# A change to a kernel

A Trainium2 kernel in raw Bass. Each change is traced through the code before it is run; then its result is given, and at the end why.

## The inputs

From the reference program:

~~~python
D_MODEL = 1024
BATCH = 1
SEQ = 128
DEPTH = 2
DEC_BATCH = 1
DEC_SEQ = 512
PAST_LEN = 128
GRID_W = 64
HEAD_DIM = 64
N_HEADS = 8
N_KV_HEADS = 2
ATTN_WIDTH = N_HEADS * HEAD_DIM
KV_WIDTH = N_KV_HEADS * HEAD_DIM
POOL_WIDTH = D_MODEL - ATTN_WIDTH
POOL_WINDOWS = (2, 4, 8, 16)
N_POOL_GROUPS = 4
POOL_GROUP_DIM = POOL_WIDTH // N_POOL_GROUPS
IN_WIDTH = ATTN_WIDTH + 2 * KV_WIDTH + POOL_WIDTH
D_FF = 2816
CONV_WIDTH = 3
Q_BLOCK = 128
ROPE_THETA = 10000.0
EPS = 1e-6
N_MOD = 6
kernel_name = 'hybrid_attn_pool_diffusion_trunk'
_drawn_inputs = setup_inputs
def setup_inputs(seed: int = 0) -> dict:
    key = jax.random.key(seed)
    ks = jax.random.split(key, 24)
    nrm = jax.random.normal
    f32 = jnp.float32
    d = D_MODEL
    return {
        'x_prompt': nrm(ks[0], (BATCH, SEQ, d), f32),
        'x_sample': nrm(ks[1], (DEC_BATCH, DEC_SEQ, d), f32),
        'cache_k': nrm(ks[2], (DEC_BATCH, DEPTH, PAST_LEN, N_KV_HEADS, HEAD_DIM), f32),
        'cache_v': nrm(ks[3], (DEC_BATCH, DEPTH, PAST_LEN, N_KV_HEADS, HEAD_DIM), f32),
        'c': nrm(ks[4], (DEC_BATCH, d), f32),
        'c_ctx': nrm(ks[5], (d,), f32),
        'w_mod': nrm(ks[6], (DEPTH, d, N_MOD * d), f32) * (0.5 * d ** -0.5),
        'b_mod': nrm(ks[7], (DEPTH, N_MOD * d), f32) * 0.01,
        'norm1_g': 1.0 + 0.05 * nrm(ks[8], (DEPTH, d), f32),
        'w_in': nrm(ks[9], (DEPTH, d, IN_WIDTH), f32) * d ** -0.5,
        'q_norm_g': 1.0 + 0.05 * nrm(ks[10], (DEPTH, HEAD_DIM), f32),
        'k_norm_g': 1.0 + 0.05 * nrm(ks[11], (DEPTH, HEAD_DIM), f32),
        'w_pool': nrm(ks[12], (DEPTH, N_POOL_GROUPS, POOL_GROUP_DIM, POOL_GROUP_DIM), f32) * POOL_GROUP_DIM ** -0.5,
        'pool_scale': 1.0 + 0.05 * nrm(ks[13], (DEPTH, POOL_WIDTH), f32),
        'w_out': nrm(ks[14], (DEPTH, d, d), f32) * d ** -0.5,
        'norm2_g': 1.0 + 0.05 * nrm(ks[15], (DEPTH, d), f32),
        'w_up': nrm(ks[16], (DEPTH, d, 2 * D_FF), f32) * d ** -0.5,
        'conv_w': nrm(ks[17], (DEPTH, CONV_WIDTH, 2 * D_FF), f32) * CONV_WIDTH ** -0.5,
        'conv_b': nrm(ks[18], (DEPTH, 2 * D_FF), f32) * 0.01,
        'w_down': nrm(ks[19], (DEPTH, D_FF, d), f32) * D_FF ** -0.5,
        'final_norm_g': 1.0 + 0.05 * nrm(ks[20], (d,), f32),
    }
def setup_inputs(seed=0):
    import zlib
    import numpy as np
    out = dict(_drawn_inputs(seed))
    spreads = {}
    factors = {'cache_k': 8.0,
     'cache_v': 6.665,
     'b_mod': 3.696,
     'q_norm_g': 8.0,
     'pool_scale': 3.926,
     'conv_b': 8.0}
    for name, (base, spread) in spreads.items():
        noise = np.random.default_rng([zlib.crc32(name.encode()), seed]).standard_normal(out[name].shape)
        drawn = base * np.exp(spread * noise) if base else spread * noise
        out[name] = __import__('jax').numpy.asarray(drawn.astype(out[name].dtype))
    for name, factor in factors.items():
        out[name] = (out[name] * factor).astype(out[name].dtype)
    return out
~~~

## The kernel

This version passes the check below. Parts that the changes do not touch are left out, as marked.

~~~python
from contextlib import ExitStack
import numpy as np
import concourse.bass as bass
from concourse import mybir
F32 = mybir.dt.float32
F32R = mybir.dt.float32r
ALU = mybir.AluOpType
ACT = mybir.ActivationFunctionType
AX_X = mybir.AxisListType.X
P = 128
HALF = P // 2
QUAD = 32
# ... lines 13 to 15 left out
WINDOWS = (2, 4, 8, 16)
PAD = max(WINDOWS) // 2
def ds(start, size):
    return bass.ds(start, size)
def shape_constants(n_prompt, n_sample, head_dim):
    ident = np.eye(P, dtype=np.float32)
    block = np.kron(np.eye(P // head_dim), np.ones((head_dim, head_dim))).astype(np.float32)
    ones = np.ones((P, P), np.float32)
    quarter = head_dim // 4
    inv = (np.float32(ROPE_THETA) ** (-np.arange(quarter, dtype=np.float32) / np.float32(quarter))).astype(np.float32)
    t = np.arange(n_sample)
    where = np.stack([t // GRID_W, t % GRID_W]).astype(np.float32)
    d = np.arange(P) % head_dim
    axis, second, freq = d // (2 * quarter), (d // quarter) % 2, d % quarter
    angle = (where[axis] * inv[freq][:, None]).astype(np.float32)
    sign = np.where(second == 1, 1.0, -1.0)[:, None]
    edges = np.ones((len(WINDOWS), 2, 2, PAD), np.float32)
    for g, w in enumerate(WINDOWS):
        for s, n in enumerate((n_prompt, n_sample)):
# ... lines 35 to 43 stand in the diff
    DEPTH, D, IN_WIDTH = w_in.shape
    TP, TS = x_prompt.shape[1], x_sample.shape[1]
    T = TP + TS
    HALF_T = T // 2
# ... lines 48 to 50 left out
    NPOOL = w_pool.shape[1]
    AW = D - NPOOL * P
# ... lines 53 to 55 left out
    NK = D // P
    NT = T // P
# ... lines 58 to 61 left out
    N_MOD = 6
# ... lines 63 to 80 left out
    THIRD = [t + 2 for L in range(DEPTH) for t in (tile_in(L), tile_up(L, 0))]
# ... lines 82 to 84 left out
    with ExitStack() as ctx:
        def sb(name, shape, dt=F32, at=ctx):
            return at.enter_context(nc.sbuf_tensor(name, shape, dt))
        def sem(name):
            return ctx.enter_context(nc.semaphore(name))
        x = sb("x", [P, NK, T])
        w_raw = sb("w_raw", [P, 2, FG, P])
        w_hi = sb("w_hi", [P, 2, FG, P], F32R)
# ... lines 93 to 103 stand in the diff
        cond = sb("cond", [P, 2, NK])
        eps = sb("eps", [P, 2])
        wp = sb("wp", [P, NPOOL, P])
        past = sb("past", [P, 2, P])
# ... lines 108 to 112 left out
        prob = [sq[:, 0, :], sq[:, 1, :], v_feat[:, :]]
        small = sb("small", [P, 3, 4])
        rtok = sb("rtok", [P, NT])
        rq = sb("rq", [P, 2, NQ * NT * 2])
        cond_cols = mod_acc[:, 0, 0:NK * QUAD].rearrange("p (k r) -> p k r", k=NK)
        first_rows = mod_acc[:, 1, 0:512]
        with ExitStack() as inputs:
            in_hi = sb("in_hi", [P, NK, T], F32R, at=inputs)
            in_lo = sb("in_lo", [P, NK, T], F32R, at=inputs)
            with ExitStack() as own:
                xin = sb("xin", [P, NT, D], at=own)
                rows = sb("rows", [P, DEPTH, 3, P], at=own)
                cond_rows = sb("cond_rows", [2 * NK, P], at=own)
                N_FIRST = 6
                w_first = sb("w_first", [P, N_FIRST, 2 * D], at=own)
# ... lines 128 to 154 left out
        pair = [ctx.enter_context(nc.psum_tensor(f"pair{i}", [P, 2 * 512], F32)) for i in range(4)]
        LIN0 = 512 - HALF_T
        lin = [pair[i][:, LIN0:LIN0 + T] for i in range(4)]
        MODP = 832
        V_BMOD, V_CONVB, V_N1, V_N2, V_PS, V_QG, V_KG = (0, 0), (0, 48), (0, 92), (0, 100), (0, 108), (0, 112), (0, 113)
# ... lines 160 to 163 left out
        def v(L, place, i, n=1):
            return vec[:, L, place[0], ds(place[1] + i, n)]
        s_const, s_rows, s_x = sem("const_loaded"), sem("rows_loaded"), [sem(f"x_loaded{b}") for b in range(5)]
        s_crow = sem("cond_rows_loaded")
        s_vec_t, s_vec = sem("vec_transposed"), sem("vec_ready")
        s_cond, s_eps = sem("cond_ready"), sem("eps_ready")
        s_xt, s_xe, s_xe_dve = sem("x_transposed"), sem("x_evacuated"), sem("x_evacuated_by_vector")
        s_c32, s_c32z = sem("cond_columns_ready"), sem("cond_columns_cleared")
        s_frow, s_ft = sem("first_rows_copied"), sem("first_transposed")
        s_xhat = sem("x_scaled")
        s_raw = [sem(f"w_loaded{i}") for i in range(2)]
        s_whi, s_wlo = sem("w_hi_ready"), sem("w_lo_ready")
        s_lin, s_free = sem("lin_done"), sem("lin_free")
        s_gain, s_mfirst = sem("gain_ready"), sem("first_used")
# ... lines 178 to 183 stand in the diff
        s_qsq, s_qst, s_qsd, s_qrs = sem("qk_squared"), sem("qk_stat"), sem("qk_std"), sem("qk_rstd_ready")
        s_nrq, s_kn, s_shuf = sem("rq_negated"), sem("key_normed"), sem("qk_shuffled")
        s_rp, s_qk = sem("rope_part"), sem("qk_ready")
        s_vf, s_vt, s_val, s_pkt, s_pk = sem("v_copied"), sem("v_transposed"), sem("values_ready"), sem("past_transposed"), sem("past_key_ready")
        s_kt, s_kout = sem("new_key_transposed"), sem("new_key_copied")
        s_past, s_wp = sem("past_loaded"), sem("w_pool_loaded")
        s_out = sem("outputs_written")
        s_upad, s_u, s_tree, s_tstep, s_pooled = sem("pads_cleared"), sem("u_ready"), sem("window_sums"), sem("tree_step"), sem("pooled")
        s_pm, s_phi, s_plo = sem("pool_mixed"), sem("pool_hi"), sem("pool_lo")
        s_qs_hi, s_qs, s_ks_hi, s_ks = sem("query_hi"), sem("query_split"), sem("key_hi"), sem("keys_split")
        s_first, s_const0 = [sem(f"first_loaded{i}") for i in range(8)], sem("ident_loaded")
        s_s, s_max, s_neg, s_exp, s_rec, s_prob = sem("scores_done"), sem("max_ready"), sem("neg_max_ready"), sem("exp_done"), sem("reciprocal_ready"), sem("prob_ready")
        s_pt, s_pte, s_o, s_ohi, s_olo = sem("prob_transposed"), sem("prob_t_ready"), sem("head_done"), sem("o_hi"), sem("o_lo")
        s_ctr, s_tap, s_silu = sem("conv_centre"), sem("conv_tap"), sem("silu_ready")
        s_act, s_ahi, s_alo = sem("act_ready"), sem("act_hi_ready"), sem("act_lo_ready")
        s_y, s_yt, s_ye, s_yn = sem("y_gained"), sem("y_transposed"), sem("y_copied"), sem("y_normed")
# ... lines 200 to 204 left out
        def unit(C, k):
            return (C - 2) * NK + k
# ... lines 207 to 224 left out
        def _(sp):
# ... lines 226 to 229 left out
            def load_mod(C, k, s):
                if C is None:
                    return
                if not isinstance(k, int) or unit(C, k) >= 2:
                    sp.wait_ge(s_macc, 2 * k + (2 * unit(C, 0) - 2))
                L, ch = C // N_MOD, C % N_MOD
                sp.dma_start(mod_raw[:, s, :], w_mod[L, ds(k * P, P), ch * D:(ch + 1) * D]).then_inc(s_mraw[s], 16)
            def load_first(k):
                if k >= N_FIRST:
                    sp.wait_ge(s_mfirst, k - N_FIRST + 1)
                sp.dma_start(w_first[:, k % N_FIRST, :], w_mod[0, k * P:(k + 1) * P, 0:2 * D]).then_inc(s_first[k], 16)
            def load_in(L, n):
                load_w(tile_in(L) + n, n % 2, w_in_v[L][:, :, IN_COLUMN[n]:IN_COLUMN[n] + P], NK)
# ... lines 243 to 246 left out
            sp.dma_start(ident, consts[:, 0:P]).then_inc(s_const0, 16)
            for b in range(NT):
                src = x_prompt[0] if b == 0 else x_sample[0, (b - 1) * P:b * P, :]
# ... lines 250 to 258 stand in the diff
            for s in range(2):
                load_mod(2, s, s)
            for L in range(DEPTH):
# ... lines 262 to 267 left out
                for n in range(N_IN):
                    if n + 4 < N_IN:
                        load_in(L, n + 4)
# ... lines 271 to 298 left out
                for g in range(NG):
                    A, B, C = mlp_chunks(L, g)
# ... lines 301 to 335 left out
            sp.wait_ge(s_out, 16 * (NT + 2 * DEPTH))
        @block.gpsimd
        def _(pool):
# ... lines 339 to 344 left out
            def add_squares(i, m):
# ... lines 346 to 350 left out
                pool.tensor_tensor(ssum[:, :], ssum[:, :], sq_slot(m), ALU.add).then_inc(s_ss, 1)
# ... lines 352 to 354 left out
            for L in range(DEPTH):
# ... lines 356 to 368 left out
                for g in range(NPOOL):
                    pool.wait_ge(s_u, 2 * (L * NPOOL + g + 1))
                    src, lo, hi = u[:, g, :], 0, U_W
                    for r in range(g + 1):
# ... lines 373 to 375 left out
                        if r == 0 and L * NPOOL + g > 0:
                            pool.wait_ge(s_pooled, L * NPOOL + g)
                        if r > 0:
                            pool.wait_ge(s_tstep, done)
                        pool.tensor_tensor(dst[:, lo:hi], src[:, lo - left:hi - left], src[:, lo + right:hi + right],
                                           ALU.add).then_inc(s_tstep, 1)
# ... lines 382 to 388 left out
                for e in range(NE):
# ... lines 390 to 397 left out
                    pool.tensor_tensor(tgt, tgt, rope[:, 1, :], ALU.add).then_inc(s_qk, 1)
# ... lines 399 to 418 left out
        def _(act_e):
            def hi(n, s, nk):
# ... lines 421 to 423 left out
                act_e.activation(w_hi[:, s, 0:nk, :], w_raw[:, s, 0:nk, :], ACT.Copy).then_inc(s_whi, 1)
            def slot_loads(n, s):
                return n // 2 + 1 if isinstance(n, int) else (n - s) // 2 + 1
            def hi_third(n, nk, w):
                act_e.wait_ge(s_raw[0], 16 * slot_loads(n, 0))
                act_e.activation(w[:, 0:nk, :], w_raw[:, 0, 0:nk, :], ACT.Copy).then_inc(s_whi, 1)
            def hi_at(base, i, s, nk):
                act_e.wait_ge(s_raw[s], 16 * (i + (base // 2 + 1)))
                act_e.wait_ge(s_lin, 2 * i + (base + s - 1))
                act_e.activation(w_hi[:, s, 0:nk, :], w_raw[:, s, 0:nk, :], ACT.Copy).then_inc(s_whi, 1)
# ... lines 434 to 440 left out
            def std(i):
                act_e.wait_ge(s_stat, i)
                act_e.activation(rtok[:, :], pair[3][:, 0:NT], ACT.Sqrt, bias=eps[:, 0:1], scale=1.0 / D).then_inc(s_sd, 1)
            def norm(i, L, which):
                std(i)
                act_e.wait_ge(s_mod, L * N_MOD + 3 * which + 1)
                for k in range(NK):
                    for ci, a, b in SEG:
                        act_e.wait_ge(s_nt, 2 * (i * NK + k) + 1 + ci)
                        act_e.activation(in_hi[:, k, a:b], norm_t[:, k % 2, a:b], ACT.Identity,
                                         bias=mod[:, L, 3 * which, ci, k:k + 1]).then_inc(s_hhi, 1)
            for src, at, n, t in ((b_mod, 0, 48, 0), (conv_b, 48, 44, 0), (norm1_g, 92, NK, 0), (norm2_g, 100, NK, 0),
                                  (pool_scale, 108, NPOOL, 0)):
# ... lines 454 to 456 left out
            act_e.activation(cond_cols[:, :, 0:2], pair[2][0:P, 0:2 * NK].rearrange("p (c k) -> p k c", c=2),
                             ACT.Silu).then_inc(s_c32, 1)
            act_e.activation(cond[:, :, :].rearrange("p a b -> p (a b)"), pair[2][0:P, 0:2 * NK], ACT.Silu).then_inc(s_cond, 1)
# ... lines 460 to 462 left out
                                    src.rearrange("l (r c) -> r l c", r=1)).then_inc(s_rows, 16)
            for tap, (t, at) in enumerate(V_TAP):
                act_e.dma_start(rows[at:at + 2 * NF, :, t, :],
# ... lines 466 to 471 stand in the diff
                    act_e.wait_ge(s_xsq, b - 1)
                act_e.activation(mod_raw[:, b % 2, :], xin[:, b, :],
                                 ACT.Square, accum_out=rtok[:, b:b + 1]).then_inc(s_xsq, 1)
            act_e.wait_ge(s_eps, 2)
            act_e.wait_ge(s_xsq, NT)
            act_e.activation(rtok[:, :], rtok[:, :], ACT.Sqrt, bias=eps[:, 0:1], scale=1.0 / D).then_inc(s_sd, 1)
            for k in range(0, NK, 2):
                act_e.wait_ge(s_xt, k + 1)
                act_e.activation(x[:, k, :], pair[2][:, 0:T], ACT.Copy).then_inc(s_xe, 1)
            for L in range(DEPTH):
                act_e.wait_ge(s_vec_t, L + 2)
                for t in range(3):
                    ins = act_e.activation(vec[:, L, t, 0:N_ROWS[t]], pair[2][:, t * P:t * P + N_ROWS[t]], ACT.Copy)
                ins.then_inc(s_vec, 1)
            hi(0, 0, NK)
            act_e.wait_ge(s_mfirst, NK)
            act_e.activation(first_rows, pair[0][:, 0:512], ACT.Copy).then_inc(s_frow, 1)
            hi(1, 1, NK)
            act_e.wait_ge(s_gain, 1)
            act_e.wait_ge(s_mod, 2)
            for k in range(NK):
                act_e.wait_ge(s_xhat, k + 1)
                for ci, a, b in SEG:
                    act_e.activation(in_hi[:, k, a:b], xhat[:, k, a:b], ACT.Identity,
                                     scale=gain[:, 0, 0, ci, k:k + 1],
                                     bias=mod[:, 0, 0, ci, k:k + 1]).then_inc(s_hhi, 1)
            for L in range(DEPTH):
# ... lines 499 to 501 left out
                def k_std():
                    act_e.wait_ge(s_qst, L * NE + 1)
                    act_e.activation(k_rstd[:, :], lin[3], ACT.Sqrt, bias=eps[:, 0:1], scale=1.0 / HD).then_inc(s_qsd, 1)
# ... lines 505 to 508 left out
                def q_hi(e):
                    act_e.wait_ge(s_qk, L * NE + e + 1)
                    for i in range(2):
                        a = i * HALF
                        act_e.activation(q_st[a:a + HALF, 2 * (e - 1) + i, :], qk[a:a + HALF, e % 3, :],
                                         ACT.Copy).then_inc(s_qs_hi, 1)
                for n in range(N_IN):
# ... lines 516 to 518 left out
                    if e is not None:
# ... lines 520 to 529 left out
                        if e == 0:
                            act_e.activation(qk[:, 0, :], lin[n % 2], ACT.Copy).then_inc(s_free, 1)
                        else:
                            act_e.activation(qk[:, e % 3, :], lin[n % 2], ACT.Copy, scale=v(L, V_QG, 0)).then_inc(s_free, 1)
                    elif n == IN_V:
                        act_e.activation(v_feat[:, :], lin[n % 2], ACT.Copy).then_inc(s_free, 1)
# ... lines 536 to 539 left out
                    if n == IN_Q + 1:
# ... lines 541 to 544 left out
                        act_e.activation(val[:, :, :], pair[2][:, 0:T].rearrange("p (t c) -> p t c", t=NT),
                                         ACT.Copy).then_inc(s_val, 1)
                        act_e.activation(keys[:, TP:TP + PAST], pair[2][:, T:T + P], ACT.Copy).then_inc(s_pk, 1)
                        act_e.wait_ge(s_val, L + 1)
# ... lines 549 to 551 left out
                        for g in range(KV // HD):
                            for a in (g * HALF, (1 - g) * HALF):
                                act_e.activation(k_hi[a:a + HALF, g, :], keys[g * HALF:(g + 1) * HALF, :],
                                                 ACT.Copy).then_inc(s_ks_hi, 1)
                    if n == IN_Q + 2:
                        act_e.wait_ge(s_kt, L + 1)
                        act_e.activation(k_out[:, :], pair[2][:, T:T + P], ACT.Copy).then_inc(s_kout, 1)
# ... lines 559 to 563 left out
                for g in range(NPOOL):
                    act_e.wait_ge(s_pm, L * NPOOL + g + 1)
# ... lines 566 to 570 left out
                for i in range(NU + 4):
                    if i < NU:
# ... lines 573 to 579 left out
                        act_e.activation(prob[i % 3][:, 0:nkeys], lin[i % 2][:, 0:nkeys], ACT.Exp,
                                         bias=small[:, i % 3, 0:1], scale=rq_of(0, i),
                                         accum_out=small[:, i % 3, 1:2]).then_inc(s_exp, 1)
                    if 2 <= i < NU + 2:
# ... lines 584 to 588 left out
                        act_e.activation(prob_place[j % 4][:, 0:nkeys], pair[2][:, 0:nkeys], ACT.Copy).then_inc(s_pte, 1)
                    if i >= 4 and (i - 3) % NH == 0:
# ... lines 591 to 593 left out
                        act_e.activation(in_hi[:, 0:NQ, b * P:(b + 1) * P], o_bank(pos), ACT.Copy).then_inc(s_ohi, 1)
# ... lines 595 to 648 left out
        def _(dve):
            def y_copy(m):
                dve.wait_ge(s_yt, m + 1)
                dve.tensor_copy(yout[:, :, m * P:(m + 1) * P],
                                pair[2 + m % 2][:, 0:T].rearrange("p (t c) -> p t c", t=NT)).then_inc(s_ye, 1)
# ... lines 654 to 668 left out
            def mod_unit(C, k, s, conds=(0, 1)):
                if C is None:
                    return
                half = k // 2 if isinstance(k, int) else (k - s) // 2
                mod_unit_at(C, k, s, half, isinstance(k, int) and k == 0, conds)
            def mod_unit_at(C, k, s, half, first, conds=(0, 1)):
                if C is None:
# ... lines 676 to 682 stand in the diff
                                          ALU.mult).then_inc(s_macc, 1)
                    else:
                        dve.wait_ge(s_macc, 2 * k + (2 * unit(C, 0) + ci - 1))
# ... lines 686 to 707 stand in the diff
                    for ci in range(2):
                        ins = dve.scalar_tensor_tensor(out=gain[:, L, ch // 3, ci, :], in0=mod[:, L, ch, ci, :],
                                                       scalar=1.0, in1=v(L, (V_N1, V_N2)[ch // 3], 0, NK),
                                                       op0=ALU.add, op1=ALU.mult)
                    ins.then_inc(s_gain, 1)
            def norm(i, L, which):
                dve.wait_ge(s_sd, i + 1)
                dve.reciprocal(rtok[:, :], rtok[:, :]).then_inc(s_rstd, 1)
                dve.wait_ge(s_bc, i + 1)
                dve.wait_ge(s_gain, 2 * L + which + 1)
                for k in range(NK + 1):
                    if k < NK:
                        for ci, a, b in SEG:
                            if k >= 2:
                                dve.wait_ge(s_h, 2 * (i * NK + k - 2) + 1 + ci)
                            dve.scalar_tensor_tensor(out=norm_t[:, k % 2, a:b], in0=x[:, k, a:b],
                                                     scalar=gain[:, L, which, ci, k:k + 1], in1=lin[3][:, a:b],
                                                     op0=ALU.mult, op1=ALU.mult).then_inc(s_nt, 1)
                    if k > 0:
                        for ci, a, b in SEG:
                            dve.wait_ge(s_hhi, 2 * (i * NK + k - 1) + 1 + ci)
                            dve.scalar_tensor_tensor(out=in_lo[:, k - 1, a:b], in0=norm_t[:, (k - 1) % 2, a:b],
                                                     scalar=mod[:, L, 3 * which, ci, k - 1:k],
                                                     in1=in_hi[:, k - 1, a:b].bitcast(F32),
                                                     op0=ALU.add, op1=ALU.subtract).then_inc(s_h, 1)
            def residual(N, s, L, ch, m):
                dve.wait_ge(s_lin, N + 1)
                for ci, a, b in SEG:
                    ins = dve.scalar_tensor_tensor(out=x[:, m, a:b], in0=lin[s][:, a:b],
                                                   scalar=mod[:, L, ch, ci, m:m + 1], in1=x[:, m, a:b],
                                                   op0=ALU.mult, op1=ALU.add)
                ins.then_inc(s_xupd, 1)
            for k in range(1, NK, 2):
                dve.wait_ge(s_xt, k + 1)
                dve.tensor_copy(x[:, k, :], pair[3][:, 0:T]).then_inc(s_xe_dve, 1)
                if k == 3:
                    dve.wait_ge(s_sd, 1)
                    dve.reciprocal(rtok[:, :], rtok[:, :]).then_inc(s_rstd, 1)
            dve.wait_ge(s_bc, 1)
            for k in range(NK):
                if k % 2 == 0:
                    dve.wait_ge(s_xe, k // 2 + 1)
                else:
                    dve.wait_ge(s_xe_dve, k // 2 + 1)
                dve.tensor_tensor(xhat[:, k, :], x[:, k, :], lin[3], ALU.mult).then_inc(s_xhat, 1)
            dve.wait_ge(s_vec, 1)
            lo(0, 0, NK)
            for C in range(2):
                mod_finish(C)
            lo(1, 1, NK)
            dve.wait_ge(s_gain, 1)
            dve.wait_ge(s_mod, 2)
            for k in range(NK):
# ... lines 761 to 763 left out
                for ci, a, b in SEG:
                    dve.tensor_scalar(sq[:, k % 2, a:b], xhat[:, k, a:b], gain[:, 0, 0, ci, k:k + 1],
                                      mod[:, 0, 0, ci, k:k + 1], ALU.mult, ALU.add).then_inc(s_nt, 1)
                for ci, a, b in SEG:
                    dve.wait_ge(s_hhi, 2 * k + 1 + ci)
                    dve.wait_ge(s_nt, 2 * k + 1 + ci)
                    dve.tensor_tensor(in_lo[:, k, a:b], sq[:, k % 2, a:b], in_hi[:, k, a:b].bitcast(F32),
                                      ALU.subtract).then_inc(s_h, 1)
            for L in range(DEPTH):
                if L > 0:
                    norm(2 * L, L, 0)
                def k_norm():
                    dve.wait_ge(s_qsd, 2 * L + 1)
                    dve.reciprocal(k_rstd[:, :], k_rstd[:, :]).then_inc(s_qrs, 1)
                    dve.wait_ge(s_qrs, 2 * L + 1)
                    dve.wait_ge(s_free, L * (N_IN - NPOOL) + 1)
# ... lines 780 to 784 left out
                def q_recip():
                    dve.wait_ge(s_qsd, 2 * L + 2)
                    dve.reciprocal(rq[:, 0, :], rq[:, 0, :]).then_inc(s_qrs, 1)
                    dve.wait_ge(s_qrs, 2 * L + 2)
                    dve.tensor_scalar(rq[:, 1, :], rq[:, 0, :], -1.0, None, ALU.mult).then_inc(s_nrq, 1)
                def shuffle(e):
                    E = L * NE + e
                    if e > 0:
                        dve.wait_ge(s_free, L * (N_IN - NPOOL) + E_TILE[e] - IN_K + 1)
# ... lines 794 to 804 left out
                def window_end(g):
                    dve.wait_ge(s_tree, 4 * (L * NPOOL + g + 1))
# ... lines 807 to 811 left out
                def pool_low(g):
                    dve.wait_ge(s_phi, L * NPOOL + g + 1)
# ... lines 814 to 817 left out
                for n in range(N_IN):
                    N = tile_in(L) + n
                    dve.wait_ge(s_lin, N + 1)
                    if n < NPOOL:
# ... lines 822 to 825 left out
                        dve.tensor_copy(u[:, n, U_S:U_S + TS], src[:, TP:T]).then_inc(s_u, 1)
# ... lines 827 to 831 left out
                    if 2 <= n < 2 + NPOOL:
                        window_end(n - 2)
                    if n == IN_Q + 1:
                        for g in range(KV // HD):
                            for i, a in enumerate((g * HALF, (1 - g) * HALF)):
                                dve.wait_ge(s_ks_hi, (L * 2 + g) * 2 + 1)
                                own = slice(g * HALF, (g + 1) * HALF)
                                dve.tensor_tensor(k_lo[a:a + HALF, g, :], keys[own, :], k_hi[own, g, :].bitcast(F32),
                                                  ALU.subtract).then_inc(s_ks, 1)
                    if n in (IN_Q + 2, IN_Q + 3):
# ... lines 842 to 847 stand in the diff
                        shuffle(NQ)
                    if g == 1:
                        q_recip()
# ... lines 851 to 853 left out
                for i in range(NU + 1):
                    if i < NU:
# ... lines 856 to 858 left out
                        dve.tensor_reduce(small[:, i % 3, 3:4], lin[i % 2][:, 0:nkeys], AX_X, ALU.max).then_inc(s_max, 1)
# ... lines 860 to 866 left out
                    if i > 0:
# ... lines 868 to 870 left out
                        dve.reciprocal(small[:, j, 2:3], small[:, j, 1:2]).then_inc(s_rec, 1)
# ... lines 872 to 875 left out
                        q_low(NQ)
                    if 5 <= i and (i - 4) % NH == 0:
                        o_low(L, (i - 4) // NH - 1)
# ... lines 879 to 884 stand in the diff
                    if m == 0:
                        dve.wait_ge(s_mod, L * N_MOD + 3)
                    residual(N, m % 2, L, 2, m)
                    lo(N + 2, m % 2, NK)
                    if L == 0 and m == 1:
                        mod_finish(3)
# ... lines 891 to 896 stand in the diff
                for g in range(NG):
                    base = tile_up(L, g)
                    A, B, C = mlp_chunks(L, g)
                    def up_iter(j, nxt, nk, chunk=None, j0=0, L=L, g=g, base=base):
                        n = (L * NG + g) * FG + j
                        for s in range(2):
                            dve.wait_ge(s_ctr, 2 * n + s + 1)
                            tap = 4 * (2 * n + s)
                            for r, (t, sh) in enumerate(((0, -1), (2, 1))):
                                for ci, a, b in SEG:
                                    d0, d1 = (a + 1, b) if sh < 0 else (a, b - 1)
                                    if r == 1:
                                        dve.wait_ge(s_tap, tap + ci + 1)
                                    ins = dve.scalar_tensor_tensor(
                                        out=conv[:, s, d0:d1], in0=up_result(g, j, s)[:, d0 + sh:d1 + sh],
                                        scalar=v(L, V_TAP[t], s * NF + g * FG + j), in1=conv[:, s, d0:d1],
                                        op0=ALU.mult, op1=ALU.add).then_inc(s_tap, 1)
# ... lines 914 to 916 left out
                                lo(2 * j + (base + 2 + s), s, nk)
                            mod_unit_at(chunk, 2 * j + (s - 2 * j0), s, j - j0, isinstance(j, int) and j == j0 and s == 0)
                    up_iter(0, base + 2, NK, A)
# ... lines 920 to 930 stand in the diff
                    down = tile_down(L, g)
                    dve.wait_ge(s_mod, (L + 1) * N_MOD)
                    for m in range(NK):
                        residual(down + m, m % 2, L, 5, m)
                        if down + m + 2 < DEPTH * PER_LAYER:
                            lo(down + m + 2, m % 2, FG if m + 2 < NK else NK)
# ... lines 937 to 942 stand in the diff
                            y_copy(m - 1)
            y_copy(NK - 1)
            dve.wait_ge(s_sd, 2 * DEPTH + 1)
            dve.reciprocal(rtok[:, :], rtok[:, :]).then_inc(s_rstd, 1)
            dve.wait_ge(s_rstd, 2 * DEPTH + 1)
            dve.wait_ge(s_ye, NK)
            for b in range(NT):
                dve.tensor_scalar(yout[:, b, :], yout[:, b, :], rtok[:, b:b + 1], None, ALU.mult).then_inc(s_yn, 1)
        @block.tensor
        def _(pe):
# ... lines 953 to 960 left out
            def linear(n, s, nk, rhs_hi, rhs_lo, dst=None, wait_k=None, order=None):
                pe.wait_ge(s_wlo, n + 1)
                order = list(order or range(nk))
                for k in order:
                    if wait_k is not None:
# ... lines 966 to 994 left out
            def stat(i, between=None):
                pe.wait_ge(s_ss, i * (NK - 1))
                if i % 2 == 1:
                    pe.wait_ge(s_olo, (i // 2 + 1) * NT)
                for part, squares in enumerate((ssum[:, :], sq[:, (NK - 1) % 2, :])):
                    if part == 1:
                        if between is not None:
                            between()
                        pe.wait_ge(s_sq, i * NK)
                    for b in range(NT):
                        ins = pe.matmul(pair[3][:, b:b + 1], squares[:, b * P:(b + 1) * P], ones[:, 0:1],
                                        start=part == 0 and b == 0, stop=part == 1, skip_group_check=True)
                ins.then_inc(s_stat, 1)
            def spread(i):
                pe.wait_ge(s_rstd, i + 1)
                for b in range(NT):
                    for lo_, hi_ in ((0, HALF_T), (HALF_T, T)):
                        a, e = max(b * P, lo_), min((b + 1) * P, hi_)
                        if a < e:
# ... lines 1014 to 1034 stand in the diff
                    pe.wait_ge(s_ye, m - 1)
                for b in range(NT):
                    ins = pe.transpose(pair[2 + m % 2][:, b * P:(b + 1) * P], yf[:, m % 2, b * P:(b + 1) * P], ident)
                ins.then_inc(s_yt, 1)
# ... lines 1039 to 1041 left out
            def mod_first(k):
                pe.wait_ge(s_first[k], 16)
                for j in range(4):
                    ins = pe.matmul(pair[0][j * QUAD:(j + 1) * QUAD, 0:512], cond_cols[:, k, :],
                                    w_first[:, k % N_FIRST, j * 512:(j + 1) * 512], start=k == 0, stop=k == NK - 1)
                ins.then_inc(s_mfirst, 1)
            pe.wait_ge(s_const0, 16)
            pe.wait_ge(s_crow, 16 * 2)
            pe.transpose(pair[2][:, 0:2 * NK], cond_rows[:, :], ident[0:2 * NK, 0:2 * NK]).then_inc(s_vec_t, 1)
            pe.wait_ge(s_c32, 1)
            pe.wait_ge(s_cond, 1)
            for k in range(NK):
                if k >= 2:
                    if k % 2 == 0:
                        pe.wait_ge(s_xe, k // 2)
                    else:
                        pe.wait_ge(s_xe_dve, k // 2)
                for b in range(NT):
                    if k == 0:
                        pe.wait_ge(s_x[b], 16)
                    ins = pe.transpose(pair[2 + k % 2][:, b * P:(b + 1) * P], xin[:, b, k * P:(k + 1) * P], ident)
                ins.then_inc(s_xt, 1)
            mod_first(0)
            N_ROW_DMAS = 5 + 4 + 3 + DEPTH
            pe.wait_ge(s_rows, 16 * N_ROW_DMAS)
            for L in range(DEPTH):
                if L == 0:
                    pe.wait_ge(s_xe, NK // 2)
                else:
                    pe.wait_ge(s_vec, L)
                for t in range(3):
                    ins = pe.transpose(pair[2][:, t * P:t * P + N_ROWS[t]], rows[0:N_ROWS[t], L, t, :],
                                       ident[0:N_ROWS[t], 0:N_ROWS[t]])
                ins.then_inc(s_vec_t, 1)
                if L == 0:
                    mod_first(1)
            pe.wait_ge(s_xe_dve, NK // 2)
            spread(0)
            for k in range(2, NK):
                mod_first(k)
            pe.wait_ge(s_frow, 1)
            for t in range(4):
                ins = pe.transpose(pair[1][:, t * P:(t + 1) * P], first_rows[:, t * P:(t + 1) * P], ident)
            ins.then_inc(s_ft, 1)
            def q_stat(E):
                pe.wait_ge(s_qsq, E + 1)
                if E % NE == 0:
                    for hf in range(2):
                        a = hf * HALF_T
                        ins = pe.matmul(lin[3][:, a:a + HALF_T], head_ones, sq[:, E % 2, a:a + HALF_T], start=True, stop=True)
                else:
                    if E % NE == 1:
                        pe.wait_ge(s_qsd, 2 * (E // NE) + 1)
                    for b in range(NT):
                        c = ((E % NE - 1) * NT + b) * 2
                        ins = pe.matmul(pair[3][:, c:c + 2], sq[:, E % 2, b * P:(b + 1) * P], head_ones[:, 0:P:HD],
                                        start=True, stop=True)
                ins.then_inc(s_qst, 1)
            for L in range(DEPTH):
                if L == 0:
                    pe.wait_ge(s_mod, 2)
# ... lines 1103 to 1106 left out
                for n in range(3, N_IN):
                    if n - 2 < IN_K:
                        pe.wait_ge(s_u, 2 * (L * NPOOL + n - 1))
                    else:
                        pe.wait_ge(s_free, L * (N_IN - NPOOL) + n - 1 - IN_K)
                    linear(tile_in(L) + n, n % 2, NK, in_hi, in_lo)
                    if n > 0 and e_of(n - 1) is not None:
                        q_stat(L * NE + e_of(n - 1))
                    if n == IN_Q:
                        pe.wait_ge(s_free, L * (N_IN - NPOOL) + IN_V - IN_K + 1)
                        pe.wait_ge(s_past, 32 * (L + 1))
                        for b in range(NT):
                            pe.transpose(pair[2][:, b * P:(b + 1) * P], v_feat[:, b * P:(b + 1) * P], ident)
                        pe.transpose(pair[2][:, T:T + P], past[:, 0, :], ident).then_inc(s_vt, 1)
                    if n == IN_Q + 2:
                        pe.wait_ge(s_pk, L + 1)
# ... lines 1123 to 1128 stand in the diff
                        pe.wait_ge(s_free, L * (N_IN - NPOOL) + N_IN - 1 + g - IN_K)
                    else:
                        pe.wait_ge(s_plo, L * NPOOL + g - 1)
# ... lines 1132 to 1135 left out
                    pe.matmul(d[:, HALF_T:T], wp[:, g, :], u[:, g, U_S + cut:U_S + TS], start=True,
# ... lines 1137 to 1141 left out
                def scores(i):
                    b, h = UNITS[i]
                    un = L * NU + i
                    if i < 2:
                        pe.wait_ge(s_plo, L * NPOOL + NPOOL - 1 + i)
# ... lines 1147 to 1156 left out
                def transpose_prob(i):
# ... lines 1158 to 1161 left out
                    else:
                        pe.wait_ge(s_val, L + 1)
# ... lines 1164 to 1211 left out
                for g in range(NG):
                    base = tile_up(L, g)
                    A, B, C = mlp_chunks(L, g)
# ... lines 1215 to 1260 left out
def kernel(**inputs):
# ... lines 1262 to 1270 left out
    db, ds_, _ = inputs['x_sample'].shape
# ... lines 1272 to 1282 left out
~~~

## The check

Each version is built for the chip and then run in the instruction-level simulator with its race detector on. The run must end, and the outputs must be finite and agree with the reference within bounds. A version can fail by a data race, a semaphore race, a deadlock, NaN or inf, wrong values, a read of memory that it has not written, or a refusal by the build. The simulator fills memory that was never written with NaN and refuses most reads of bytes that still belong to an earlier tile.

## Change 1, to the kernel above

~~~diff
--- before.py
+++ after.py
@@ -35,9 +35,10 @@
             at = np.concatenate([np.arange(PAD), np.arange(n - PAD, n)])
             count = np.clip(at + w - w // 2, 0, n) - np.clip(at - w // 2, 0, n)
             edges[g, s] = (w / count).reshape(2, PAD)
+    fold = np.tile(np.eye(QUAD), (P // QUAD, P // QUAD))
     return np.concatenate([
         ident, block, ones, np.cos(angle), (np.sin(angle) * sign),
-        np.broadcast_to(edges.reshape(1, -1), (P, edges.size))], axis=1).astype(np.float32)
+        np.broadcast_to(edges.reshape(1, -1), (P, edges.size)), fold], axis=1).astype(np.float32)
 def build(nc, x_prompt, x_sample, cache_k, cache_v, c, c_ctx, w_mod, b_mod, norm1_g, w_in,
           q_norm_g, k_norm_g, w_pool, pool_scale, w_out, norm2_g, w_up, conv_w, conv_b,
           w_down, final_norm_g, consts, y_prompt, y_sample, new_k, new_v):
@@ -93,11 +94,13 @@
         w_lo = sb("w_lo", [P, 2, FG, P], F32R)
         mod_raw = sb("mod_raw", [P, 2, D])
         mod_acc = sb("mod_acc", [P, 2, D])
+        mod_part = sb("mod_part", [P, 2, D // QUAD])
         n_const = consts.shape[1]
         cst = sb("cst", [P, n_const])
         ident, head_ones, ones = (cst[:, i * P:(i + 1) * P] for i in range(3))
         cos, sin = (cst[:, 3 * P + i * TS:3 * P + (i + 1) * TS] for i in range(2))
-        edge = cst[:, 3 * P + 2 * TS:n_const].rearrange("p (g s e c) -> p g s e c", g=NPOOL, s=2, e=2)
+        fold = cst[:, n_const - P:n_const]
+        edge = cst[:, 3 * P + 2 * TS:n_const - P].rearrange("p (g s e c) -> p g s e c", g=NPOOL, s=2, e=2)
         vec = sb("vec", [P, DEPTH, 3, P])
         mod = sb("mod", [P, DEPTH, N_MOD, 2, NK])
         gain = sb("gain", [P, DEPTH, 2, 2, NK])
@@ -178,6 +181,7 @@
         s_xsq = sem("x_squares_summed")
         s_mraw = [sem(f"mod_loaded{i}") for i in range(2)]
         s_macc, s_mred, s_mod = sem("mod_accumulated"), sem("mod_reduced"), sem("mod_ready")
+        s_mpart = sem("mod_part_summed")
         s_xupd, s_sq, s_ss, s_ss0 = sem("x_updated"), sem("squares_ready"), sem("squares_summed"), sem("sum_cleared")
         s_stat, s_sd, s_rstd, s_bc = sem("stat_done"), sem("std_ready"), sem("rstd_ready"), sem("rstd_spread")
         s_nt, s_hhi, s_h = sem("normed"), sem("h_hi_ready"), sem("h_ready")
@@ -250,9 +254,7 @@
                 sp.dma_start(xin[:, b, :], src).then_inc(s_x[b], 16)
             for k in range(NK):
                 load_first(k)
-                if k >= NK - 2:
-                    load_in(0, k - (NK - 2))
-            for n in range(2, 4):
+            for n in range(4):
                 load_in(0, n)
             sp.dma_start(cst[:, P:n_const], consts[:, P:n_const]).then_inc(s_const, 16)
             sp.wait_ge(s_xsq, NT)
@@ -466,6 +468,9 @@
                                 conv_w[:, tap, :].rearrange("l (r c) -> r l c", c=P)).then_inc(s_rows, 16)
             for L in range(DEPTH):
                 act_e.dma_start(rows[44:44 + NK, L, 2, :], final_norm_g.rearrange("(r c) -> r c", c=P)).then_inc(s_rows, 16)
+            for k in range(0, NK, 4):
+                act_e.wait_ge(s_xt, k + 1)
+                act_e.activation(x[:, k, :], pair[2][:, 0:T], ACT.Copy).then_inc(s_xe, 1)
             for b in range(NT):
                 act_e.wait_ge(s_x[b], 16)
                 if b >= 2:
@@ -676,7 +681,7 @@
                     return
                 dve.wait_ge(s_mraw[s], 16 * half + 16 * (unit(C, 0) // 2 + 1))
                 if first and C > 2:
-                    dve.wait_ge(s_mred, C - 2)
+                    dve.wait_ge(s_mpart, C - 2)
                 for ci in conds:
                     if first:
                         dve.tensor_scalar(mod_acc[:, ci, :], mod_raw[:, s, :], cond[:, ci, 0:1], None,
@@ -686,22 +691,33 @@
                         dve.scalar_tensor_tensor(out=mod_acc[:, ci, :], in0=mod_raw[:, s, :],
                                                  scalar=cond[:, ci, ds(k, 1)], in1=mod_acc[:, ci, :],
                                                  op0=ALU.mult, op1=ALU.add).then_inc(s_macc, 1)
+            def mod_part_sums(C):
+                if C is None:
+                    return
+                dve.wait_ge(s_macc, 2 * unit(C, NK))
+                if C > 2:
+                    dve.wait_ge(s_mred, C - 2)
+                dve.tensor_reduce(mod_part[:, :, :].rearrange("p i b -> p (i b)"),
+                                  mod_acc[:, :, :].rearrange("p i (b r) -> p (i b) r", r=QUAD), AX_X, ALU.add,
+                                  apply_transpose=True).then_inc(s_mpart, 1)
             def mod_finish(C):
                 if C is None:
                     return
                 L, ch = C // N_MOD, C % N_MOD
                 if C < 2:
                     dve.wait_ge(s_ft, 1)
-                else:
-                    dve.wait_ge(s_mred, C - 1)
-                for ci in range(2):
-                    if C < 2:
+                    for ci in range(2):
                         sums = pair[1][:, 0:512].rearrange("p (t j r) -> p j t r", t=4, j=4)[:, 2 * C:2 * C + 2, :, ci]
                         ins = dve.tensor_tensor(mod[:, L, ch, ci, :].rearrange("p (j t) -> p j t", j=2), sums,
                                                 v(L, V_BMOD, ch * NK, NK).rearrange("p (j t) -> p j t", j=2), ALU.add)
-                    else:
-                        sums = pair[2][:, MODP + ci * NK:MODP + (ci + 1) * NK]
-                        ins = dve.tensor_tensor(mod[:, L, ch, ci, :], sums, v(L, V_BMOD, ch * NK, NK), ALU.add)
+                else:
+                    dve.wait_ge(s_mred, C - 1)
+                    for r in range(P // QUAD):
+                        rows_ = slice(r * QUAD, (r + 1) * QUAD)
+                        sums = pair[2][rows_, MODP:MODP + 2 * D // QUAD].rearrange("p (i k r) -> p i k r", i=2, r=P // QUAD)
+                        bias = vec[rows_, L, V_BMOD[0], V_BMOD[1] + ch * NK:V_BMOD[1] + (ch + 1) * NK]
+                        ins = dve.tensor_tensor(mod[rows_, L, ch, :, :], sums[:, :, :, r],
+                                                bias.rearrange("p (o k) -> p o k", o=1).to_broadcast([QUAD, 2, NK]), ALU.add)
                 ins.then_inc(s_mod, 1)
                 if ch % 3 == 1:
                     dve.wait_ge(s_mod, C + 1)
@@ -842,6 +858,8 @@
                         q_low(n - IN_Q - 1)
                     for k in units_at.get(n, ()):
                         mod_unit(2, k, k % 2)
+                    if L == 0 and n == 5:
+                        mod_part_sums(2)
                 for g in range(NPOOL):
                     pool_low(g)
                     if g == 0:
@@ -879,6 +897,8 @@
                     if L == 0 and i % 2 == 0 and 4 <= i < 4 + 4 * NK:
                         k = i // 4 - 1
                         mod_unit(3, k, k % 2, (i % 4 // 2,))
+                    if L == 0 and i == 4 + 4 * NK:
+                        mod_part_sums(3)
                 o_low(L, NT - 1)
                 for m in range(N_OUT):
                     N = tile_out(L) + m
@@ -891,6 +911,8 @@
                     if L == 0 and 1 <= m <= 4:
                         for s in range(2):
                             mod_unit(4, 2 * (m - 1) + s, s)
+                    if L == 0 and m == 4:
+                        mod_part_sums(4)
                     if L == 0 and m == NK - 1:
                         mod_finish(4)
                 norm(2 * L + 1, L, 1)
@@ -920,11 +942,13 @@
                     up_iter(1, base + 4, NK, A)
                     with dve.Fori(2, 4) as j:
                         up_iter(j, None, NK, A)
+                    mod_part_sums(A)
                     up_iter(4, base + 10, NK)
                     mod_finish(A)
                     up_iter(5, base + 12, NK, B, 5)
                     with dve.Fori(6, 9) as j:
                         up_iter(j, None, NK, B, 5)
+                    mod_part_sums(B)
                     up_iter(9, base + 20, NK)
                     mod_finish(B)
                     up_iter(FG - 1, base + 2 * FG, FG)
@@ -937,6 +961,8 @@
                         if 1 <= m <= 4:
                             for s in range(2):
                                 mod_unit(C, 2 * (m - 1) + s, s)
+                        if m == 4:
+                            mod_part_sums(C)
                         if m == NK - 1:
                             mod_finish(C)
                         if L == DEPTH - 1 and g == NG - 1 and m > 0:
@@ -1014,21 +1040,21 @@
                             ins = pe.matmul(lin[3][:, a:e], rtok[:, b:b + 1].to_broadcast([P, P]),
                                             ident[:, a - b * P:e - b * P], start=True, stop=True)
                 ins.then_inc(s_bc, 1)
-            def mod_reduce(C, part=None):
+            def mod_reduce(C):
                 if C is None:
                     return
-                if part != 1:
-                    pe.wait_ge(s_macc, 2 * unit(C, NK))
-                    pe.wait_ge(s_mod, C)
-                for r in range(2 * NK) if part is None else range(part * NK, (part + 1) * NK):
-                    ins = pe.matmul(pair[2][:, MODP + r:MODP + r + P], mod_acc[:, r // NK, (r % NK) * P:(r % NK + 1) * P],
-                                    ones, start=True, stop=True)
-                if part != 0:
-                    ins.then_inc(s_mred, 1)
+                pe.wait_ge(s_mpart, C - 1)
+                pe.wait_ge(s_mod, C)
+                pe.matmul(pair[2][:, MODP:MODP + 2 * D // QUAD], fold, mod_part[:, :, :].rearrange("p i b -> p (i b)"),
+                          start=True, stop=True).then_inc(s_mred, 1)
+            def keep_busy(n):
+                for _ in range(n):
+                    pe.matmul(pair[2][:, 0:P], ident, ones, start=True, stop=True)
             def norm_stat(i, C):
-                stat(i, lambda: mod_reduce(C, 0))
-                mod_reduce(C, 1)
+                stat(i, lambda: mod_reduce(C))
+                keep_busy(3)
                 spread(i)
+                keep_busy(8)
             def y_transpose(m):
                 pe.wait_ge(s_y, m + 1)
                 if m >= 2:
@@ -1123,6 +1149,8 @@
                         pe.wait_ge(s_kn, L + 1)
                         pe.transpose(pair[2][:, T:T + P], keys[:, 0:P], ident).then_inc(s_kt, 1)
                 pe.wait_ge(s_wp, 16 * (L + 1))
+                pe.wait_ge(s_val, L + 1)
+                keep_busy(15)
                 for g in range(NPOOL):
                     pe.wait_ge(s_pooled, L * NPOOL + g + 1)
                     if g < 2:
~~~

### Trace

1. The hunks, in order.
 - `shape_constants`: adds `fold` [128,128] as the last columns of `consts`.
 - Allocation: `mod_part` [P,2,32] (256 B per partition); `fold` view of `cst` (512 B more); `edge` now ends at `n_const - P`.
 - New semaphore `s_mpart`.
 - Sync queue: `load_in(0, 0)` moves after `load_first(7)`, so `load_in(0, 0..3)` all stand after all eight `load_first`.
 - ACT queue: a new loop `for k in range(0, NK, 4)` copies `pair[2]` to `x[:, k, :]` and increments `s_xe`, ahead of the `xin` squares.
 - DVE: the first `mod_acc` overwrite waits on `s_mpart`; new `mod_part_sums`; `mod_finish` works per quadrant; calls to `mod_part_sums` for chunks 2, 3, 4, A, B, C.
 - PE: `mod_reduce` becomes one matmul with `fold`; `keep_busy` writes `pair[2][:, 0:P]`; `norm_stat` reordered; a `s_val` wait and `keep_busy(15)` before pool mixing.

2. `fold` and the views. Column order is ident, block, ones, cos, sin, edges, fold. `cst[:, n_const - P:n_const]` is exactly the last 128 columns, and `edge` takes the rest: 4·2·2·8 = 128 columns. The bytes arrive with `sp.dma_start(cst[:, P:n_const], ...)`, which increments `s_const`. This closes.

3. The arithmetic of the reduction. `mod_acc` is read as 64 blocks of 32 columns. If the transposing reduce treats each 32×32 block, partition 32q+j of `mod_part[:, i, b]` holds the sum over quadrant q's 32 rows of column 32b+j. The matmul gives out[m, n] = sum over k with k%32 == m%32, so the four quadrants are added. `mod_finish` takes b = 4k+r for rows 32r..32r+31, which is feature 128k+32r+j. That matches `mod[p, ..., k]` = feature 128k+p. Output columns are 832 to 895, inside the second bank of `pair[2]` (512 to 1023). The VectorE operands start in the same quadrant r, one from PSUM and one from SBUF. The values close.

4. Semaphore counts of the new chain. `mod_part_sums(2)` waits `s_macc` >= 2·unit(2,8) = 16, then makes `s_mpart` 1. `mod_reduce(2)` waits `s_mpart` >= 1. `mod_part_sums(3)` waits `s_mred` >= 1, so `mod_part` has been read before it is overwritten. The first unit of chunk 3 waits `s_mpart` >= 1, so `mod_acc` has been read. For chunk 3, units run at even i from 4 to 34, and i = 36 sums them; with 40 units (5 blocks, 8 heads) the loop reaches 36. Closed, except that the PE places that call `mod_reduce` for these chunks are left out.

5. The moved `load_in`. Does the later issue starve anything? `load_first(6)` and `load_first(7)` wait `s_mfirst` >= 1 and 2, raised by `mod_first(0)` and `mod_first(1)`. Those need `w_first`, the cond columns, the x transposes and, for `mod_first(1)`, also `s_rows`, `s_xe` >= 4 and the transposes of `rows` for L = 0, not `w_raw`. The four loads keep the order 0, 1, 2, 3. This move makes no cycle by itself.

6. The new ACT loop. NK = 1024/128 = 8, so `range(0, NK, 4)` is k = 0 and k = 4. The lines are `act_e.wait_ge(s_xt, k + 1)` and an activation `.then_inc(s_xe, 1)`. The old loop `for k in range(0, NK, 2)` with the same body is untouched and stands later, after the squares and the `Sqrt`. Does the new loop meet the counts PE waits for?

7. PE by hand. The loop has `if k >= 2`: even k waits `pe.wait_ge(s_xe, k // 2)`, odd k waits `s_xe_dve` >= k // 2, then five transposes and one `s_xt` increment.
 - k=0: no such wait; waits `s_x[0..4]`, `s_xt` = 1.
 - k=1: `s_xt` = 2.
 - ACT, new loop k=0: `s_xt` >= 1 holds; copies `pair[2]`; `s_xe` = 1.
 - PE k=2: `s_xe` >= 1 holds; `s_xt` = 3.
 - DVE k=1: `s_xt` >= 2 holds; `s_xe_dve` = 1.
 - PE k=3: `s_xe_dve` >= 1 holds; `s_xt` = 4.
 - PE k=4: waits `s_xe` >= 2.
 - ACT, new loop k=4: waits `s_xt` >= 5.

8. Can anything else release either side? `s_xt` reaches 5 only when PE finishes k=4. Every printed `s_xe` increment is on ACT: the new loop and the old loop, and the old loop comes after the blocked wait in ACT's program. DVE increments `s_xe_dve`, a different semaphore. The k=2 copy, which would have made `s_xe` 2, is in the old loop, behind the wait. PE waits for ACT's second increment; ACT waits for PE's fifth. This is a cycle on any schedule, since the Trainium skill says each engine has its own instruction stream, synchronized only by semaphores, and ACT's queue is strict FIFO.

9. The other engines then stop too. DVE at k=3 copies, then waits `s_sd` >= 1, which ACT raises only after the squares, past its blocked wait. The sync queue issues `load_first(0..5)` and stops at `s_mfirst` >= 1, because `mod_first(0)` follows the transpose loop. Nothing reaches an output.

10. Does an earlier failure precede the stop? Before it ACT does the silu copies and one copy of `pair[2]` gated by `s_xt` >= 1; PE rewrites `pair[2]` at k=2 only after `s_xe` >= 1. DVE reads `pair[3]` under `s_xt` >= 2, and PE rewrites it after `s_xe_dve`. No unordered access is met there. The `s_xe` increments come from one engine in order.

11. The build. Growth is 768 B per partition and the total cannot be formed from the printed allocations. `tensor_reduce` with `apply_transpose=True` reads fp32 SBUF in 32-column blocks; VectorE has a 32×32 transpose. The Trainium skill does not say whether the reduce accepts it, which leaves a small chance of a refusal. `keep_busy` uses legal fp32 matmuls into 128 columns of one bank, and its neighbouring readers beyond `s_val` are partly left out; it lies after the stop in any case.

12. Weighing: the new reduction chain closes on its arithmetic and counts. The added ACT loop is certain to block: ACT at `s_xt` >= 5, PE at `s_xe` >= 2, with no other incrementer. The forecast is a deadlock in the x transposes at the start, with build refusal only a remote alternative.

Verdict before the run: it deadlocks (chance of passing: 3 in 100).

### Result

The version deadlocked.

~~~text
DeadlockException: Deadlock detected!
simulate(): machine quiescent with 48 timeline(s) still parked — deadlock:
  core 0 I-1175: parked on SemWait { wait: SyncWait { sync_type: semaphore, id: 112, ant_name: Some("x_transposed"), wait_mode: sem_ge_imm, wait_value: Some(5), wait_reg: None }, receive_overhead_ns: 8 }
  core 0 I-2749: parked on SemWait { wait: SyncWait { sync_type: semaphore, id: 140, ant_name: Some("std_ready"), wait_mode: sem_ge_imm, wait_value: Some(1), wait_reg: None }, receive_overhead_ns: 7 }
  core 0 I-5946: parked on SemWait { wait: SyncWait { sync_type: semaphore, id: 113, ant_name: Some("x_evacuated"), wait_mode: sem_ge_imm, wait_value: Some(2), wait_reg: None }, receive_overhead_ns: 29 }
[cut]
~~~

## Trying a fix

Steps 7 and 8 found it: "x_transposed" parked at 5 is ACT, "x_evacuated" at 2 is PE. A repair must copy each even block once, in order: k = 0 and 2 early, 4 and 6 late. Otherwise the old loop recopies overwritten blocks.

~~~diff
--- before.py
+++ after.py
@@ -469,5 +469,5 @@
             for L in range(DEPTH):
                 act_e.dma_start(rows[44:44 + NK, L, 2, :], final_norm_g.rearrange("(r c) -> r c", c=P)).then_inc(s_rows, 16)
-            for k in range(0, NK, 4):
+            for k in range(0, NK // 2, 2):
                 act_e.wait_ge(s_xt, k + 1)
                 act_e.activation(x[:, k, :], pair[2][:, 0:T], ACT.Copy).then_inc(s_xe, 1)
@@ -481,5 +481,5 @@
             act_e.wait_ge(s_xsq, NT)
             act_e.activation(rtok[:, :], rtok[:, :], ACT.Sqrt, bias=eps[:, 0:1], scale=1.0 / D).then_inc(s_sd, 1)
-            for k in range(0, NK, 2):
+            for k in range(NK // 2, NK, 2):
                 act_e.wait_ge(s_xt, k + 1)
                 act_e.activation(x[:, k, :], pair[2][:, 0:T], ACT.Copy).then_inc(s_xe, 1)
~~~

The early copies need `s_xt` at 1 and 3, which PE reaches with `s_xe` at 1. `s_xe` = 2 then frees k = 4, and ACT goes on to the squares. `s_sd` frees DVE at k = 3; the late copies bring `s_xe` to 4, still after the squares. No space is added. The remaining risk is a second fault in the reduction chain, whose PE calls and `units_at` are left out. Chance of passing: 83 in 100.

The patched version passed the check.

The pass confirms that each even block copied once, in PE's order, removes the cycle; it was not run on a chip. The patch cures the fault; k = 4 gives up its early place to k = 2. "A repair must copy" with "4 and 6 late" is too strict: by the printed counts all four could stand ahead of the squares. The forecast's risk in the left-out PE calls and `units_at` did not show.

## Why change 1 failed

The rule comes from the code: program order and two counts form a cycle when a copy that the producer needs next stands, on the same engine, behind a wait for a count that the producer reaches only after that copy. Before the change, `range(0, NK, 2)` on ACT copied every even k in the order in which PE reused `pair[2]`, so each wait had its increment ahead of it. A chip would hang as well: the Trainium skill names unsatisfiable semaphore waits as a cause of hangs (not run).

The trace in hindsight. The forecast was right. Step 7 decided it by walking PE, ACT and DVE copy by copy, and step 8 excluded another incrementer among the printed lines. Step 9's DVE wait on `s_sd` is also in the message.

Step 3 rested on "If the transposing reduce treats each 32×32 block", and step 11 left a refusal of `apply_transpose=True` open. The simulator ran, so the build accepted it; the patched version leaves that reduce as it was and passed, which leaves little of the doubt for the simulator. Step 4 left the `mod_reduce` call sites unseen; in the patched version they did not block the run.

To carry over. When a loop of waited copies is added or moved on one engine, walk the producer's reuse waits copy by copy: a copy it needs next must not stand, in the same queue, behind a wait that the producer can meet only after that copy.
